# Rebalancing the feed-forward prologue: residual add and one weight split moved from GpSimd to VectorE, second norm's statistics deferred past the first FFN half

A Trainium2 kernel in raw Bass, reviewed for correctness before it was run.

## The reference

~~~python
import jax, jax.numpy as jnp
from jax import lax
import numpy as np
D_MODEL = 1024
BATCH = 1
SEQ = 512
DEPTH = 1
DEC_BATCH = 8
DEC_SEQ = 1
PAST_LEN = 1024
PAGE_SIZE = 128
MIX_WIDTH = D_MODEL
CONV_CH = MIX_WIDTH // 2
CONV_K = 31
HEAD_DIM = 64
N_HEADS = (MIX_WIDTH - CONV_CH) // HEAD_DIM
N_KV = 2
GQA_R = N_HEADS // N_KV
ROT_DIM = HEAD_DIM // 4
ROPE_THETA = 500000.0
CMP_LEN = 32
CMP_STRIDE = 16
CMP_HIDDEN = 2 * HEAD_DIM
SEL_BLOCK = 64
N_SEL = 16
WINDOW = 512
Q_BLOCK = 64
D_FF = 4 * D_MODEL
N_IN = 2 * CONV_CH + N_HEADS * HEAD_DIM + 6 * N_KV * HEAD_DIM + 3 * N_HEADS
EPS = 1e-6
NEG = -1e30
kernel_name = 'hymba_conformer_nsa_decode_step'
def rms_norm(x, g):
    xf = x.astype(jnp.float32)
    y = xf * lax.rsqrt(jnp.mean(xf * xf, -1, keepdims=True) + EPS)
    return (y * g.astype(jnp.float32)).astype(x.dtype)
def layer_norm(x, g, b):
    xf = x.astype(jnp.float32)
    xc = xf - jnp.mean(xf, -1, keepdims=True)
    y = xc * lax.rsqrt(jnp.mean(xc * xc, -1, keepdims=True) + EPS)
    return (y * g.astype(jnp.float32) + b.astype(jnp.float32)).astype(x.dtype)
def rope(x, pos):
    half = ROT_DIM // 2
    inv = jnp.power(jnp.float32(ROPE_THETA), -jnp.arange(half, dtype=jnp.float32) * 2.0 / ROT_DIM)
    ang = pos.astype(jnp.float32)[:, None] * inv[None, :]
    cos = jnp.cos(ang)[:, None, :]
    sin = jnp.sin(ang)[:, None, :]
    xf = x[..., :ROT_DIM].astype(jnp.float32)
    x1, x2 = xf[..., :half], xf[..., half:]
    rot = jnp.concatenate([x1 * cos - x2 * sin, x2 * cos + x1 * sin], -1).astype(x.dtype)
    return jnp.concatenate([rot, x[..., ROT_DIM:]], -1)
def masked_softmax(s, mask):
    s = jnp.where(mask, s.astype(jnp.float32), NEG)
    e = jnp.exp(s - jnp.max(s, -1, keepdims=True)) * mask
    return e / jnp.maximum(jnp.sum(e, -1, keepdims=True), 1e-30)
def compress(rows, w1, b1, w2, pe):
    B, T = rows.shape[:2]
    nch = T // CMP_STRIDE
    ch = rows[:, :nch * CMP_STRIDE].reshape(B, nch, CMP_STRIDE, N_KV, HEAD_DIM)
    first = jnp.einsum('bnjgd,jdh->bngh', ch, w1[:CMP_STRIDE])
    second = jnp.einsum('bnjgd,jdh->bngh', ch, w1[CMP_STRIDE:])
    bias = b1 + jnp.einsum('jd,jdh->h', pe, w1)
    h = jax.nn.gelu(first[:, :-1] + second[:, 1:] + bias)
    return jnp.einsum('bngh,hd->bngd', h, w2)
def overlap_matrix(n_cmp, n_blk):
    i = np.arange(n_cmp)[:, None]
    j = np.arange(n_blk)[None, :]
    lo = np.maximum(i * CMP_STRIDE, j * SEL_BLOCK)
    hi = np.minimum(i * CMP_STRIDE + CMP_LEN, (j + 1) * SEL_BLOCK)
    return jnp.asarray((np.maximum(hi - lo, 0) // CMP_STRIDE).astype(np.float32))
def cmp_and_select(q, q_pos, kc, vc, n_blk):
    n_cmp = kc.shape[1]
    s = jnp.einsum('btgrd,bngd->btgrn', q, kc).astype(jnp.float32) * (HEAD_DIM ** -0.5)
    c_end = jnp.arange(n_cmp) * CMP_STRIDE + (CMP_LEN - 1)
    vis = c_end[None, :] <= q_pos[:, None]
    p = masked_softmax(s, vis[None, :, None, None, :])
    o_c = jnp.einsum('btgrn,bngd->btgrd', p, vc.astype(jnp.float32))
    imp = jnp.einsum('btgn,nj->btgj', p.sum(3), overlap_matrix(n_cmp, n_blk))
    blk = jnp.arange(n_blk)[None, :]
    cur = (q_pos // SEL_BLOCK)[:, None]
    future = (blk > cur)[None, :, None, :]
    forced = ((blk == 0) | (blk == cur) | (blk == cur - 1))[None, :, None, :]
    score = jnp.where(future, -jnp.inf, jnp.where(forced, jnp.inf, imp))
    vals, idx = lax.top_k(score, min(N_SEL, n_blk))
    return o_c, idx, vals > -jnp.inf
def sel_branch(q, q_pos, ks, vs, idx, valid):
    B, Tq, G, n = idx.shape
    s = jnp.einsum('btgrd,btgnkd->btgrnk', q, ks).astype(jnp.float32) * (HEAD_DIM ** -0.5)
    kpos = idx[..., None] * SEL_BLOCK + jnp.arange(SEL_BLOCK)
    ok = (kpos <= q_pos[None, :, None, None, None]) & valid[..., None]
    p = masked_softmax(s.reshape(B, Tq, G, GQA_R, n * SEL_BLOCK), ok.reshape(B, Tq, G, 1, n * SEL_BLOCK))
    return jnp.einsum('btgrm,btgmd->btgrd', p, vs.reshape(B, Tq, G, n * SEL_BLOCK, HEAD_DIM).astype(jnp.float32))
def win_branch(q, q_pos, kw, vw, k_pos):
    s = jnp.einsum('btgrd,blgd->btgrl', q, kw).astype(jnp.float32) * (HEAD_DIM ** -0.5)
    kp = k_pos[None, :]
    qp = q_pos[:, None]
    ok = (kp <= qp) & (kp >= qp - WINDOW) & (kp >= 0)
    p = masked_softmax(s, ok[None, :, None, None, :])
    return jnp.einsum('btgrl,blgd->btgrd', p, vw.astype(jnp.float32))
def gate_combine(g, o_c, o_s, o_w):
    return g[:, :, 0, ..., None] * o_c + g[:, :, 1, ..., None] * o_s + g[:, :, 2, ..., None] * o_w
def nsa_prompt(q, k_cmp, v_cmp, k_sel, v_sel, k_win, v_win, gates, cmp_k, cmp_v):
    B, T = q.shape[:2]
    kc = compress(k_cmp, *cmp_k)
    vc = compress(v_cmp, *cmp_v)
    n_blk = T // SEL_BLOCK
    ks_b = k_sel.reshape(B, n_blk, SEL_BLOCK, N_KV, HEAD_DIM)
    vs_b = v_sel.reshape(B, n_blk, SEL_BLOCK, N_KV, HEAD_DIM)
    pad = ((0, 0), (WINDOW, 0), (0, 0), (0, 0))
    kw_pad = jnp.pad(k_win, pad)
    vw_pad = jnp.pad(v_win, pad)
    bidx = jnp.arange(B)[:, None, None, None]
    gidx = jnp.arange(N_KV)[None, None, :, None]
    def one_block(start):
        q_pos = start + jnp.arange(Q_BLOCK)
        q_c = lax.dynamic_slice_in_dim(q, start, Q_BLOCK, 1)
        g_c = lax.dynamic_slice_in_dim(gates, start, Q_BLOCK, 1)
        o_c, idx, valid = cmp_and_select(q_c, q_pos, kc, vc, n_blk)
        o_s = sel_branch(q_c, q_pos, ks_b[bidx, idx, :, gidx], vs_b[bidx, idx, :, gidx], idx, valid)
        kw = lax.dynamic_slice_in_dim(kw_pad, start, WINDOW + Q_BLOCK, 1)
        vw = lax.dynamic_slice_in_dim(vw_pad, start, WINDOW + Q_BLOCK, 1)
        k_pos = start - WINDOW + jnp.arange(WINDOW + Q_BLOCK)
        o_w = win_branch(q_c, q_pos, kw, vw, k_pos)
        return gate_combine(g_c, o_c, o_s, o_w).astype(q.dtype)
    out = lax.map(one_block, jnp.arange(T // Q_BLOCK) * Q_BLOCK)
    return jnp.moveaxis(out, 0, 1).reshape(B, T, N_HEADS * HEAD_DIM)
def nsa_sample(q, q_pos, k_cmp, v_cmp, k_sel, v_sel, k_win, v_win, gates, pool_k_cmp, pool_v_cmp,
               pool_k_sel, pool_v_sel, buf_k_win, buf_v_win, page_table, cmp_k, cmp_v):
    B, Tq = q.shape[:2]
    past = page_table.shape[1] * PAGE_SIZE
    def past_rows(pool):
        return pool[page_table].reshape(B, past, N_KV, HEAD_DIM)
    kc = compress(jnp.concatenate([past_rows(pool_k_cmp), k_cmp], 1), *cmp_k)
    vc = compress(jnp.concatenate([past_rows(pool_v_cmp), v_cmp], 1), *cmp_v)
    n_blk = -(-(past + Tq) // SEL_BLOCK)
    nb_past = past // SEL_BLOCK
    nb_new = n_blk - nb_past
    o_c, idx, valid = cmp_and_select(q, q_pos, kc, vc, n_blk)
    sub = PAGE_SIZE // SEL_BLOCK
    bidx = jnp.arange(B)[:, None, None, None]
    gidx = jnp.arange(N_KV)[None, None, :, None]
    jp = jnp.minimum(idx, nb_past - 1)
    page = page_table[bidx, jp // sub]
    off = jp % sub
    jn = jnp.clip(idx - nb_past, 0, nb_new - 1)
    from_past = (idx < nb_past)[..., None, None]
    def gather(pool, new):
        pool_b = pool.reshape(pool.shape[0], sub, SEL_BLOCK, N_KV, HEAD_DIM)
        new_b = jnp.pad(new, ((0, 0), (0, nb_new * SEL_BLOCK - Tq), (0, 0), (0, 0)))
        new_b = new_b.reshape(B, nb_new, SEL_BLOCK, N_KV, HEAD_DIM)
        return jnp.where(from_past, pool_b[page, off, :, gidx], new_b[bidx, jn, :, gidx])
    o_s = sel_branch(q, q_pos, gather(pool_k_sel, k_sel), gather(pool_v_sel, v_sel), idx, valid)
    wb = buf_k_win.shape[1]
    kw = jnp.concatenate([buf_k_win, k_win], 1)
    vw = jnp.concatenate([buf_v_win, v_win], 1)
    k_pos = past - wb + jnp.arange(wb + Tq)
    o_w = win_branch(q, q_pos, kw, vw, k_pos)
    o = gate_combine(gates, o_c, o_s, o_w).astype(q.dtype).reshape(B, Tq, N_HEADS * HEAD_DIM)
    return o, kw[:, -wb:], vw[:, -wb:]
def mixer_in(x, pos, g_pre, w_in):
    B, T, _ = x.shape
    z = rms_norm(x, g_pre) @ w_in
    c0 = 2 * CONV_CH
    c1 = c0 + N_HEADS * HEAD_DIM
    c2 = c1 + 6 * N_KV * HEAD_DIM
    u = z[..., :CONV_CH] * jax.nn.sigmoid(z[..., CONV_CH:c0])
    q = rope(z[..., c0:c1].reshape(B, T, N_HEADS, HEAD_DIM), pos).reshape(B, T, N_KV, GQA_R, HEAD_DIM)
    kv = z[..., c1:c2].reshape(B, T, 6, N_KV, HEAD_DIM)
    gates = jax.nn.sigmoid(z[..., c2:].astype(jnp.float32)).reshape(B, T, 3, N_KV, GQA_R)
    return (u, q, rope(kv[:, :, 0], pos), kv[:, :, 1], rope(kv[:, :, 2], pos), kv[:, :, 3],
            rope(kv[:, :, 4], pos), kv[:, :, 5], gates)
def dwconv(u_ext, w, b):
    y = lax.conv_general_dilated(u_ext, w[:, None, :].astype(u_ext.dtype), window_strides=(1,), padding='VALID',
                                 dimension_numbers=('NWC', 'WIO', 'NWC'), feature_group_count=CONV_CH)
    return y + b
def conv_tail(y, ln_g, ln_b):
    return jax.nn.silu(layer_norm(y, ln_g, ln_b))
def layer_out(x, conv_y, o_nsa, w_out, g_post, g_pre2, w_up, w_down, g_post2):
    mix = jnp.concatenate([conv_y, o_nsa.astype(conv_y.dtype)], -1) @ w_out
    h = x + rms_norm(mix, g_post)
    f = jnp.square(jax.nn.relu(rms_norm(h, g_pre2) @ w_up)) @ w_down
    return h + rms_norm(f, g_post2)
def setup_inputs(seed: int = 0) -> dict:
    key = jax.random.key(seed)
    ks = jax.random.split(key, 32)
    n_pages = PAST_LEN // PAGE_SIZE
    n_pool = (DEC_BATCH * n_pages * 5) // 4
    wb = min(WINDOW, PAST_LEN)
    def nrm(k, shape, s):
        return jax.random.normal(k, shape, jnp.float32) * s
    def gain(k, n):
        return 1.0 + nrm(k, (DEPTH, n), 0.05)
    pool = (DEPTH, n_pool, PAGE_SIZE, N_KV, HEAD_DIM)
    win = (DEPTH, DEC_BATCH, wb, N_KV, HEAD_DIM)
    page_table = jax.random.permutation(ks[9], n_pool)[:DEC_BATCH * n_pages]
    page_table = page_table.reshape(DEC_BATCH, n_pages).astype(jnp.int32)
    return {
        'x_prompt': nrm(ks[0], (BATCH, SEQ, D_MODEL), 1.0),
        'x_sample': nrm(ks[1], (DEC_BATCH, DEC_SEQ, D_MODEL), 1.0),
        'cache_k_cmp': nrm(ks[2], pool, 1.0),
        'cache_v_cmp': nrm(ks[3], pool, 1.0),
        'cache_k_sel': nrm(ks[4], pool, 1.0),
        'cache_v_sel': nrm(ks[5], pool, 1.0),
        'cache_k_win': nrm(ks[6], win, 1.0),
        'cache_v_win': nrm(ks[7], win, 1.0),
        'cache_conv': nrm(ks[8], (DEPTH, DEC_BATCH, CONV_K - 1, CONV_CH), 0.5),
        'page_table': page_table,
        'g_pre_mix': gain(ks[10], D_MODEL),
        'w_in': nrm(ks[11], (DEPTH, D_MODEL, N_IN), D_MODEL ** -0.5),
        'conv_w': nrm(ks[12], (DEPTH, CONV_K, CONV_CH), CONV_K ** -0.5),
        'conv_b': nrm(ks[13], (DEPTH, CONV_CH), 0.01),
        'conv_ln_g': gain(ks[14], CONV_CH),
        'conv_ln_b': nrm(ks[15], (DEPTH, CONV_CH), 0.01),
        'cmp_k_w1': nrm(ks[16], (DEPTH, CMP_LEN, HEAD_DIM, CMP_HIDDEN), (CMP_LEN * HEAD_DIM) ** -0.5),
        'cmp_k_b1': nrm(ks[17], (DEPTH, CMP_HIDDEN), 0.01),
        'cmp_k_w2': nrm(ks[18], (DEPTH, CMP_HIDDEN, HEAD_DIM), CMP_HIDDEN ** -0.5),
        'cmp_k_pe': nrm(ks[19], (DEPTH, CMP_LEN, HEAD_DIM), 0.1),
        'cmp_v_w1': nrm(ks[20], (DEPTH, CMP_LEN, HEAD_DIM, CMP_HIDDEN), (CMP_LEN * HEAD_DIM) ** -0.5),
        'cmp_v_b1': nrm(ks[21], (DEPTH, CMP_HIDDEN), 0.01),
        'cmp_v_w2': nrm(ks[22], (DEPTH, CMP_HIDDEN, HEAD_DIM), CMP_HIDDEN ** -0.5),
        'cmp_v_pe': nrm(ks[23], (DEPTH, CMP_LEN, HEAD_DIM), 0.1),
        'w_out': nrm(ks[24], (DEPTH, MIX_WIDTH, D_MODEL), MIX_WIDTH ** -0.5),
        'g_post_mix': gain(ks[25], D_MODEL),
        'g_pre_ffn': gain(ks[26], D_MODEL),
        'w_up': nrm(ks[27], (DEPTH, D_MODEL, D_FF), D_MODEL ** -0.5),
        'w_down': nrm(ks[28], (DEPTH, D_FF, D_MODEL), D_FF ** -0.5),
        'g_post_ffn': gain(ks[29], D_MODEL),
    }
def reference(x_prompt, x_sample, cache_k_cmp, cache_v_cmp, cache_k_sel, cache_v_sel, cache_k_win, cache_v_win,
              cache_conv, page_table, g_pre_mix, w_in, conv_w, conv_b, conv_ln_g, conv_ln_b,
              cmp_k_w1, cmp_k_b1, cmp_k_w2, cmp_k_pe, cmp_v_w1, cmp_v_b1, cmp_v_w2, cmp_v_pe,
              w_out, g_post_mix, g_pre_ffn, w_up, w_down, g_post_ffn):
    pos_p = jnp.arange(x_prompt.shape[1])
    pos_s = page_table.shape[1] * PAGE_SIZE + jnp.arange(x_sample.shape[1])
    hp, hs = x_prompt, x_sample
    st = [[] for _ in range(14)]
    for l in range(DEPTH):
        cmp_k = (cmp_k_w1[l], cmp_k_b1[l], cmp_k_w2[l], cmp_k_pe[l])
        cmp_v = (cmp_v_w1[l], cmp_v_b1[l], cmp_v_w2[l], cmp_v_pe[l])
        out_w = (w_out[l], g_post_mix[l], g_pre_ffn[l], w_up[l], w_down[l], g_post_ffn[l])
        u, q, kc, vc, ks, vs, kw, vw, gt = mixer_in(hp, pos_p, g_pre_mix[l], w_in[l])
        cy = conv_tail(dwconv(jnp.pad(u, ((0, 0), (CONV_K - 1, 0), (0, 0))), conv_w[l], conv_b[l]),
                       conv_ln_g[l], conv_ln_b[l])
        o = nsa_prompt(q, kc, vc, ks, vs, kw, vw, gt, cmp_k, cmp_v)
        wb = min(WINDOW, hp.shape[1])
        for i, a in enumerate((kc, vc, ks, vs, kw[:, -wb:], vw[:, -wb:], u[:, -(CONV_K - 1):])):
            st[i].append(a)
        hp = layer_out(hp, cy, o, *out_w)
        u, q, kc, vc, ks, vs, kw, vw, gt = mixer_in(hs, pos_s, g_pre_mix[l], w_in[l])
        u_ext = jnp.concatenate([cache_conv[l], u], 1)
        cy = conv_tail(dwconv(u_ext, conv_w[l], conv_b[l]), conv_ln_g[l], conv_ln_b[l])
        o, kw_buf, vw_buf = nsa_sample(q, pos_s, kc, vc, ks, vs, kw, vw, gt, cache_k_cmp[l], cache_v_cmp[l],
                                       cache_k_sel[l], cache_v_sel[l], cache_k_win[l], cache_v_win[l],
                                       page_table, cmp_k, cmp_v)
        for i, a in enumerate((kc, vc, ks, vs, kw_buf, vw_buf, u_ext[:, -(CONV_K - 1):])):
            st[7 + i].append(a)
        hs = layer_out(hs, cy, o, *out_w)
    s = [jnp.stack(a) for a in st]
    return (hp, hs, s[0], s[1], s[2], s[3], s[4], s[5], s[6], s[7], s[8], s[9], s[10], s[11], s[12], s[13])
_drawn_inputs = setup_inputs
def setup_inputs(seed=0):
    import zlib
    import numpy as np
    out = dict(_drawn_inputs(seed))
    spreads = {}
    factors = {'conv_b': 3.956, 'conv_ln_b': 7.813, 'cmp_k_b1': 64.0, 'cmp_k_pe': 8.0, 'cmp_v_b1': 8.0}
    for name, (base, spread) in spreads.items():
        noise = np.random.default_rng([zlib.crc32(name.encode()), seed]).standard_normal(out[name].shape)
        drawn = base * np.exp(spread * noise) if base else spread * noise
        out[name] = __import__('jax').numpy.asarray(drawn.astype(out[name].dtype))
    for name, factor in factors.items():
        out[name] = (out[name] * factor).astype(out[name].dtype)
    return out
~~~

## The kernel before

This version passed the check below.

Parts that the change does not touch are left out, as marked.

~~~python
from contextlib import ExitStack
import numpy as np
import concourse.bass as bass
from concourse import mybir
F32 = mybir.dt.float32
F32R = mybir.dt.float32r
BF16 = mybir.dt.bfloat16
I32 = mybir.dt.int32
U32 = mybir.dt.uint32
ALU = mybir.AluOpType
ACT = mybir.ActivationFunctionType
AX = mybir.AxisListType
P = 128
D = 1024
KT = D // P
TP = 512
NS = 8
T = TP + NS
HT = T // 2
QT = TP // P
CH = 512
CT = CH // P
TAPS = 31
HD = 64
NH = 8
G = 2
R = NH // G
PAST = 1024
PAGE = 128
NPG = PAST // PAGE
WIN = 512
STRIDE = 16
NCH_S = PAST // STRIDE
NCH_P = TP // STRIDE
NBLK = PAST // 64
EPS = 1e-6
NEG = -1e30
B_CK, B_CV, B_IN, B_PK, B_PV, B_OUT, B_FFN = 0, 1, 2, 11, 12, 13, 17
N_BLOCKS = B_FFN + 32
N_Z = 18
BW = KT * 2 * P
V_GPRE, V_CB, V_LG, V_LB, V_GPOST, V_GPRE2, V_GPOST2 = 0, 8, 12, 16, 20, 28, 36
V_B1, V_CW, V_PE = 44, 46, 46 + CT * TAPS
N_VEC = V_PE + 32
C_ID, C_PERM, C_COS, C_SIN = 0, 128, 256, 256 + T
C_MASK = C_SIN + T
C_VIS = C_MASK + 128
C_VISB = C_VIS + 128
C_HM = C_VISB + 128
C_BM = C_HM + 24
C_RS = C_BM + 8
C_EB = C_RS + 64
C_OV = C_EB + 64
C_J = C_OV + 16
C_CI = C_J + 14
C_PAR = C_CI + 2
N_C = C_PAR + 2
ROPE = (1, 0, 1, 0, 1, 0, 1, 1, 1, 1)
TOKSLOT = {0: 0, 1: 1, 2: 2, 4: 3}
UNITS = [(r, g, br, i) for r in range(R) for g in range(G) for br in range(2) for i in range(QT)]
N_UNITS = len(UNITS)
NORM_AT = {5: (0, 1), 6: (2, 3, 4), 7: (5, 6, 7)}
LAG = 3
def SPLITS(b):
    return b + 1 if b < B_PK else b - 1
Y_DVE = [(k, slice(0, T)) for k in range(5)] + [(5, slice(0, HT))]
Y_POOL = [(6, slice(0, T)), (7, slice(0, T)), (5, slice(HT, T))]
DV_CMAX, DV_PN, DV_DROP, DV_SMAX, DV_WMAX, DV_PS, DV_P = 1, 11, 20, 22, 23, 29, 33
DP_PN, DP_IM1, DP_IM2, DP_PTS, DP_PT, DP_OT = 1, 2, 3, 4, 5, 6
PC_DONE = 10
TV_SUM, TV_XC = 3, 4
TV_NRM = TV_XC + CT + 1
def hymba_step(nc, A):
    ctx = ExitStack()
    with ctx:
        def psum(name):
            return ctx.enter_context(nc.psum_tensor(name, [P, 2, 512], F32))
        def sem(name):
            return ctx.enter_context(nc.semaphore(name))
        def region(*groups):
            out, most = {}, 0
            for group in groups:
                size = 0
                with ExitStack() as scope:
                    for name, shape, dt in group:
                        out[name] = scope.enter_context(nc.sbuf_tensor(name, shape, dt))
# ... lines 87 to 89 left out
            ctx.enter_context(nc.sbuf_tensor("space_of_" + groups[0][0][0], [P, most // 4], F32))
            return out
        def sb(name, shape, dt=F32):
            return ctx.enter_context(nc.sbuf_tensor(name, shape, dt))
# ... lines 94 to 138 left out
        XW = 260
# ... lines 140 to 156 left out
        with ExitStack() as pre:
            for name, shape, dt in base:
                out[name] = pre.enter_context(nc.sbuf_tensor(name, shape, dt))
            with ExitStack() as scope:
                for name, shape, dt in cmp_:
                    out[name] = scope.enter_context(nc.sbuf_tensor(name, shape, dt))
            for name, shape, dt in mixer:
                out[name] = pre.enter_context(nc.sbuf_tensor(name, shape, dt))
            for group in (inproj, attn, tail):
                with ExitStack() as scope:
                    for name, shape, dt in group:
                        out[name] = scope.enter_context(nc.sbuf_tensor(name, shape, dt))
# ... lines 169 to 174 left out
        XH, XL = [out["XH0"], out["XH1"]], [out["XL0"], out["XL1"]]
# ... lines 176 to 186 left out
        PA, PB, PR, PS = psum("PA"), psum("PB"), psum("PR"), psum("PS")
        PZ = [PA, PB]
# ... lines 189 to 233 left out
        NORMS = range(4)
        A_wblk = A["wblk"]
        @block.sync
        def _(sp):
            sp.dma_start(vec[:, :], A["vecs"]).then_inc(s_vec, 16)
            sp.dma_start(ident[:, :], A["consts"][:, 0:P]).then_inc(s_vec, 16)
            sp.dma_start(wraw[0][:, :], A_wblk[0]).then_inc(s_raw[0], 16)
            sp.dma_start(w2[:, :, :], A["w2"]).then_inc(s_misc, 16)
            sp.dma_start(swap[:, 0:64], A["consts"][:, 64:P]).then_inc(s_misc, 16)
            sp.dma_start(swap[:, 64:P], A["consts"][:, 0:64]).then_inc(s_misc, 16)
            sp.wait_ge(s_rc[0], 16)
            sp.dma_start(xT[:, :, :], A["x_fm"]).then_inc(s_x, 16)
            sp.dma_start(wraw[1][:, :], A_wblk[1]).then_inc(s_raw[1], 16)
            sp.dma_start(cst[:, 0:C_CI - C_PERM], A["consts"][:, P:C_CI]).then_inc(s_cst, 16)
            sp.dma_start(C(C_PAR, 2), A["consts"][:, C_PAR:C_PAR + 2]).then_inc(s_cst, 16)
# ... lines 249 to 252 left out
            with sp.Fori(1, 6) as i:
                for s in range(2):
                    sp.wait_ge(s_split, 2 * i + s - 1)
                    load(s, 2 * i + s)
            sp.wait_ge(s_split, SPLITS(10))
            sp.dma_start(wraw[0][:, :], A_wblk[12]).then_inc(s_raw[0], 16)
            for b in (13, 14):
                sp.wait_ge(s_pcm, b - 12)
                sp.dma_start(wraw[b % 2][:, :], A_wblk[b]).then_inc(s_raw[b % 2], 16)
            with sp.Fori(0, (N_BLOCKS - 15) // 2) as i:
                for e in range(2):
                    sp.wait_ge(s_split, 12 + 2 * i + e)
                    load(1 - e, 15 + 2 * i + e)
            for k, sm, n in ((0, s_yd, 1), (1, s_yd, 2), (6, s_yp, 1), (2, s_yd, 3), (3, s_yd, 4), (7, s_yp, 2),
                             (4, s_yd, 5), (5, s_yd, 6)):
                sp.wait_ge(sm, n)
                if k == 5:
                    sp.wait_ge(s_yp, 3)
                sp.dma_start(A["y_fm"][:, k, :], xT[:, k, :]).then_inc(s_out, 16)
            sp.wait_ge(s_out, 16 * (KT + 4))
            sp.wait_ge(s_tokst, 16 * 10)
            sp.wait_ge(s_kcd, 16 * 2)
        @block.gpsimd
        def _(pool):
# ... lines 277 to 279 left out
            pool.wait_ge(s_pt, 32)
            pool.tensor_scalar(idx[:, 0:4], pt_i[:, 0:4], 8.0, C(C_CI, 1), ALU.mult, ALU.add).then_inc(s_idx, 1)
            pool.tensor_scalar(idx[:, 4:12], pt_i[:, 4:12], 16.0, C(C_CI + 1, 1), ALU.mult, ALU.add)\
                .then_inc(s_idx, 1)
            pool.wait_ge(s_init, 6)
            def split(b, s, raw_count, n_split, free_sem=None, free_count=0):
                pool.wait_ge(s_raw[s], raw_count)
                if free_sem is not None:
                    pool.wait_ge(free_sem, free_count)
                pool.tensor_tensor(wH[s][:, :], wraw[s][:, :], zero[:, :].broadcast_to([P, BW]), ALU.add)\
                    .then_inc(s_whi, 1)
                pool.wait_ge(s_whi, n_split)
                pool.tensor_tensor(wL[s][:, :], wraw[s][:, :], wH[s][:, :].bitcast(F32), ALU.subtract)\
                    .then_inc(s_split, 1)
            pools_c = [A["pool_kc"], A["pool_vc"]]
            def gather(u):
# ... lines 296 to 321 left out
            pool.wait_ge(s_wgs, 1)
            pool.tensor_tensor(wgL[:, :], wg[:, :], wgH[:, :].bitcast(F32), ALU.subtract).then_inc(s_wgs, 1)
            split(8, 0, 16 * 5, 9, s_grp, 10)
            split(9, 1, 16 * 5, 10, s_grp, 12)
# ... lines 326 to 328 left out
            def dec_load(i):
                kv, b = divmod(i, NS)
                pool.indirect_dma_start(rks[i % 2][:, :], None, pools_s[kv],
                                        bass.IndirectOffsetOnAxis(ap=idx[:, 4 + b:5 + b], axis=0))\
                    .then_inc(s_dec[i % 2], 16)
            dec_load(0)
            dec_load(1)
            for i in range(2, 2 * NS):
                if i < NS + 2:
                    pool.wait_ge(s_kt, 3 * (i - 1))
                else:
                    pool.wait_ge(s_dpv, i - NS - 1)
                dec_load(i)
            split(13, 1, 16 * 7, 12, s_grp, 16)
            split(14, 0, 16 * 8, 13, s_grp, 18)
            split(15, 1, 16 * 8, 14, s_grp, 20)
            split(16, 0, 16 * 9, 15, s_grp, 22)
            split(17, 1, 16 * 9, 16, s_grp, 24)
            for k in range(KT):
                pool.wait_ge(s_scaled, k + 1)
                pool.tensor_tensor(xT[:, k, :], xT[:, k, :], mixT[:, k, :], ALU.add).then_inc(s_res, 1)
            pool.wait_ge(s_ahi, 1)
            pool.tensor_tensor(wL[0][:, :], wraw[0][:, :], wH[0][:, :].bitcast(F32), ALU.subtract).then_inc(s_split, 1)
            with pool.Fori(0, (N_BLOCKS - 19) // 2) as i:
                for e in range(2):
                    split(19, 1 - e, 16 * (10 + i + e), 17 + 2 * i + e, s_grp, 28 + 4 * i + 2 * e)
            for k in range(1, 6):
                pool.wait_ge(s_fsq, k + 1)
                if k >= 2:
                    pool.wait_ge(s_acc, k - 1)
                pool.tensor_tensor(rl0[:, :], rl0[:, :], (h20, h21)[k % 2][:, :], ALU.add).then_inc(s_acc, 1)
            pool.wait_ge(s_rinv, 4)
            pool.wait_ge(s_fg, KT)
            for j, (k, c) in enumerate(Y_POOL):
                pool.tensor_tensor(fs[:, k, c], fs[:, k, c], rb[:, c], ALU.mult).then_inc(s_ypm, 1)
                pool.wait_ge(s_ypm, j + 1)
                pool.tensor_tensor(xT[:, k, c], xT[:, k, c], fs[:, k, c], ALU.add).then_inc(s_yp, 1)
        @block.scalar
        def _(act):
            def square(norm, k, src):
                if k >= 3:
                    act.wait_ge(s_add, 6 * norm + k - 2)
                act.activation(sqb[k][:, :].rearrange("p (a b) -> p a b", a=2) if norm == 1 else sqb[k][:, :],
                               src, ACT.Square).then_inc(s_sq, 1)
            def root(norm, mean):
                act.wait_ge(s_st, norm + 1)
                act.activation(rb[:, :].rearrange("p (a b) -> p a b", a=2), mean[:, :, 0:HT], ACT.Sqrt,
                               bias=epsc[:, :]).then_inc(s_std, 1)
            n_warm = [0]
            def load_table(f):
# ... lines 379 to 402 left out
            act.wait_ge(s_raw[0], 16)
            act.activation(wH[0][:, :], wraw[0][:, :], ACT.Copy).then_inc(s_whi, 1)
            act.wait_ge(s_vec, 32)
            for u in range(8):
# ... lines 407 to 415 left out
                if 2 <= u < 4:
                    act.wait_ge(s_x, 16)
                    for k in range(4 * (u - 2), 4 * (u - 1)):
                        square(0, k, xT[:, k, :])
                if u == 4:
                    act.wait_ge(s_init, 6)
                    root(0, PB)
                if u >= 5:
                    norm_hi(NORM_AT[u])
# ... lines 425 to 546 left out
            act.wait_ge(s_tp, 1 + CT)
            act.activation(rb[:, :].rearrange("p (a b) -> p a b", a=2), PB[:, :, 0:HT], ACT.Sqrt, bias=epsc[:, :])\
                .then_inc(s_ta, 1)
            window_load(NS + 6)
# ... lines 551 to 571 left out
            for s in range(N_UNITS + LAG):
# ... lines 573 to 580 left out
                if s < N_UNITS:
# ... lines 582 to 585 left out
                    act.activation(Pb[s % 4][:, 0:(i + 1) * P], PZ[s // 2 % 2][:, s % 2, 0:(i + 1) * P], ACT.Exp,
                                   bias=smx[:, s:s + 1], accum_out=sms[:, s:s + 1]).then_inc(s_ex, 1)
                if s >= 20 and s % 16 == 4 and s < N_UNITS:
                    rr = s // 16 - 1
                    act.wait_ge(s_pv, 16 * (rr + 1))
                    act.activation(actH[CT + rr][:, 0:TP], PS[:, rr % 2, :], ACT.Copy).then_inc(s_oh, 1)
            act.wait_ge(s_pv, N_UNITS)
            act.activation(actH[KT - 1][:, 0:TP], PS[:, 1, :], ACT.Copy).then_inc(s_oh, 1)
            load_table(ACT.Sqrt)
            for k in range(KT):
                act.wait_ge(s_grp, N_Z + k + 1)
                square(1, k, PZ[k % 2][:, :, 0:HT])
            root(1, PS)
            act.wait_ge(s_raw[0], 16 * 10)
            act.activation(wH[0][:, :], wraw[0][:, :], ACT.Copy).then_inc(s_ahi, 1)
            for k in range(KT):
                act.wait_ge(s_res, k + 1)
                act.activation(actH[k], xT[:, k, :], ACT.Copy, scale=vec[:, V_GPRE2 + k:V_GPRE2 + k + 1])\
                    .then_inc(s_nh, 1)
            for k in range(KT):
                square(2, k, xT[:, k, :])
            root(2, PS)
            for fh in range(2):
                def hidden(j, c, h_dst):
                    f = 16 * fh + 4 * j + c
                    act.wait_ge(s_evt, 8 + 8 * fh + f + 1)
                    if not isinstance(j, int) or fh or f >= 2:
                        act.wait_ge(s_hl, f - 1)
                    act.activation(h2[c % 2][:, :], rl[c % 2][:, :], ACT.Square).then_inc(s_h2, 1)
                    act.wait_ge(s_h2, f + 1)
                    act.activation(h_dst, h2[c % 2][:, :], ACT.Copy).then_inc(s_hh, 1)
                if fh == 0:
                    for c in range(4):
                        hidden(0, c, hH[:, c, :])
                with act.Fori(1 - fh, 4) as j:
                    for c in range(4):
                        hidden(j, c, hH[:, bass.ds(4 * j + c, 1), :].rearrange("p o t -> p (o t)"))
            act.wait_ge(s_hl, 32)
            fsq = [rl0, h21, h20, h21, h20, h21, sq[0], sq[1]]
            for k in range(KT):
                act.wait_ge(s_evt, 8 + 48 - 8 + k + 1)
                if 3 <= k < 6:
                    act.wait_ge(s_acc, k - 2)
                act.activation(fsq[k][:, :], fs[:, k, :], ACT.Square).then_inc(s_fsq, 1)
                act.activation(fs[:, k, :], fs[:, k, :], ACT.Copy, scale=vec[:, V_GPOST2 + k:V_GPOST2 + k + 1])\
                    .then_inc(s_fg, 1)
            root(3, PS)
        @block.vector
        def _(dve):
            def chain(ins, sm, n):
                ins.then_inc(sm, 1)
                dve.wait_ge(sm, n)
            def add_square(norm, k):
                dve.wait_ge(s_sq, KT * norm + k + 1)
                if 6 * norm + k >= 2:
                    dve.wait_ge(s_add, 6 * norm + k - 1)
                dve.tensor_tensor(sq[0][:, :], sq[0][:, :], sqb[k][:, :], ALU.add).then_inc(s_add, 1)
            def rinv(norm):
                dve.wait_ge(s_std, norm + 1)
                dve.reciprocal(rb[:, :], rb[:, :]).then_inc(s_rinv, 1)
                dve.wait_ge(s_rinv, norm + 1)
            def norm_lo(k):
                dve.wait_ge(s_nh, k + 1)
                dve.tensor_tensor(actL[k], sq[k % 2][:, :], actH[k].bitcast(F32), ALU.subtract).then_inc(s_nl, 1)
            dve.wait_ge(s_vec, 32)
            for i, X in enumerate((XH[0], XH[1], XL[0], XL[1])):
                ins = dve.memset(X[:, :, 256:XW].bitcast(U32), 0)
                ins.then_inc(s_pei if i < 2 else s_pel, 1)
            dve.wait_ge(s_whi, 1)
            dve.tensor_tensor(wL[0][:, :], wraw[0][:, :], wH[0][:, :].bitcast(F32), ALU.subtract).then_inc(s_split, 1)
            def cmp_out_evac(u):
                kv, pr = divmod(u, 4)
# ... lines 658 to 660 left out
            for u in range(8):
                kv, pr = divmod(u, 4)
                if pr == 0:
                    dve.wait_ge(s_pel, 2)
                    dve.wait_ge(s_pe, kv + 1)
                    dve.tensor_tensor(XL[u % 2][:, :, 256:258], vec[:, V_PE + 16 * kv:V_PE + 16 * kv + 16]
                                      .rearrange("p (a j) -> p j a", a=2), XH[u % 2][:, :, 256:258].bitcast(F32),
                                      ALU.subtract).then_inc(s_pec, 1)
                for i in range(4):
                    c = slice(2 * i, 2 * i + 2)
                    dve.wait_ge(s_xh, 4 * u + i + 1)
                    dve.tensor_tensor(XL[u % 2][:, c, 0:256], PR[:, i % 2, :].rearrange("p (j n) -> p j n", j=2),
                                      XH[u % 2][:, c, 0:256].bitcast(F32), ALU.subtract).then_inc(s_xl, 1)
                if 2 <= u < 4:
                    for k in range(max(4 * (u - 2), 1), min(4 * (u - 1), KT - 1)):
                        add_square(0, k)
                if u == 4:
                    dve.wait_ge(s_std, 1)
                    dve.reciprocal(rb[:, 0:HT], rb[:, 0:HT]).then_inc(s_rh, 1)
                if u == 5:
                    dve.reciprocal(rb[:, HT:T], rb[:, HT:T]).then_inc(s_rinv, 1)
                    dve.wait_ge(s_rh, 1)
                    dve.wait_ge(s_rinv, 1)
                if u >= 5:
                    for k in NORM_AT[u]:
                        if k >= 2:
                            dve.wait_ge(s_nl, k - 1)
                        dve.scalar_tensor_tensor(out=sq[k % 2][:, :], in0=xT[:, k, :],
                                                 scalar=vec[:, V_GPRE + k:V_GPRE + k + 1], in1=rb[:, :],
                                                 op0=ALU.mult, op1=ALU.mult).then_inc(s_nt, 1)
                        if k >= 1:
                            norm_lo(k - 1)
                if pr == 1:
                    dve.wait_ge(s_cmm, u)
                    dve.tensor_tensor(biasc[:, kv:kv + 1], PA[:, (u - 1) % 2, 256:257],
                                      vec[:, V_B1 + kv:V_B1 + kv + 1], ALU.add).then_inc(s_bias, 1)
                if u >= 2:
                    cmp_out_evac(u - 2)
# ... lines 699 to 734 left out
            def rope(z):
# ... lines 736 to 751 left out
                else:
                    dst = qT[:, j - 3, :]
                dve.tensor_tensor(dst, t1[:, :], t2[:, :], ALU.add).then_inc(s_rope, 1)
            def tok_evac_s(c):
                dve.wait_ge(s_tok, c + 1)
# ... lines 757 to 877 left out
            dve.wait_ge(s_ys, CT)
            dve.tensor_reduce(yC[:, :, TP:T], ctmp[:, :, :, :], AX.X, ALU.add).then_inc(s_ys, 1)
            dve.wait_ge(s_ys, CT + 1)
            dve.tensor_tensor(yC[:, :, TP:T], yC[:, :, TP:T],
                              vec[:, V_CB:V_CB + CT].unsqueeze(2).broadcast_to([P, CT, NS]), ALU.add).then_inc(s_ys, 1)
            tv = [0]
            def tvi(ins, wait=True):
# ... lines 885 to 905 left out
            dve.wait_ge(s_cS, 1)
            cv(dve.tensor_tensor(p4, PR[:, :, :].rearrange("p a (i h n) -> p (a i) h n", i=2, h=NH), visb, ALU.add))
            cv(dve.tensor_reduce(cmx, p3, AX.X, ALU.max))
            cv(dve.tensor_tensor(p3, p3, cmx.unsqueeze(2).broadcast_to([P, 32, 32]), ALU.subtract))
            dve.wait_ge(s_tp, 1)
            for t in range(CT):
                y3 = yC[:, t, :].rearrange("p (a b) -> p a b", a=2)
                tvi(dve.tensor_tensor(y3, y3, PB[:, :, 0:HT], ALU.subtract), wait=False)
            assert tv[0] == TV_XC - 1 + CT
            dve.wait_ge(s_cX, 1)
            cv(dve.tensor_tensor(p4, p4, vis, ALU.mult))
            cv(dve.tensor_reduce(csum, p3, AX.X, ALU.add))
            cv(dve.tensor_scalar_max(csum, csum, 1e-30))
            cv(dve.reciprocal(cinv, csum))
            for g in range(G):
                cinv_g = cinv.rearrange("p (i r g) -> p i r g", i=QT, r=R)[:, :, :, g]
# ... lines 922 to 924 left out
            dve.wait_ge(s_ta, CT + 1)
            tvi(dve.reciprocal(rb[:, :], rb[:, :]))
            for t in range(CT):
                tvi(dve.tensor_tensor(yC[:, t, :], yC[:, t, :], rb[:, :], ALU.mult), wait=False)
            assert tv[0] == TV_NRM - 1 + CT
            for t in range(CT):
                dve.wait_ge(s_ta, CT + 1 + 2 * (t + 1))
                tvi(dve.tensor_tensor(actL[t], sq[t % 2][:, :], actH[t].bitcast(F32), ALU.subtract), wait=False)
            dve.wait_ge(s_dA, 8)
            for g in range(G):
                h = slice(g * HD, (g + 1) * HD)
                v(dve.tensor_tensor(oL[h, :, TP:T],
                                    PS[h, 0, 0:64].rearrange("p (b g r) -> p g r b", b=NS, g=G)[:, g],
                                    oH[h, :, TP:T].bitcast(F32), ALU.subtract))
            for s in range(N_UNITS + 1):
                if s < N_UNITS:
# ... lines 941 to 944 left out
                if s >= 1:
# ... lines 946 to 949 left out
                    dve.wait_ge(s_sm, 2 * u + 1)
                    dve.reciprocal(smr[:, u:u + 1], sms[:, u:u + 1]).then_inc(s_sm, 1)
                    dve.wait_ge(s_sm, 2 * u + 2)
                    gc = 8 * (1 + br) + g * R + r
                    dve.tensor_scalar(Pb[u % 4][:, 0:(i + 1) * P], Pb[u % 4][:, 0:(i + 1) * P], smr[:, u:u + 1],
                                      gtok[:, i, gc:gc + 1], ALU.mult, ALU.mult).then_inc(s_pn, 1)
                if s >= 20 and s % 16 == 4 and s < N_UNITS:
                    rr = s // 16 - 1
                    dve.wait_ge(s_oh, rr + 1)
                    dve.tensor_tensor(actL[CT + rr][:, 0:TP], PS[:, rr % 2, :], actH[CT + rr][:, 0:TP].bitcast(F32),
                                      ALU.subtract).then_inc(s_ol, 1)
            dve.wait_ge(s_oh, R)
            dve.tensor_tensor(actL[KT - 1][:, 0:TP], PS[:, 1, :], actH[KT - 1][:, 0:TP].bitcast(F32), ALU.subtract)\
                .then_inc(s_ol, 1)
            for k in range(KT):
                dve.wait_ge(s_grp, N_Z + k + 1)
                dve.wait_ge(s_sq, KT + k + 1)
                if 1 <= k < KT - 1:
                    add_square(1, k)
                dve.tensor_scalar(mixT[:, k, :].rearrange("p (a b) -> p a b", a=2), PZ[k % 2][:, :, 0:HT],
                                  vec[:, V_GPOST + k:V_GPOST + k + 1], None, ALU.mult).then_inc(s_evt, 1)
            dve.wait_ge(s_evt, KT)
            rinv(1)
            for j in range(KT + 2):
                if j < KT:
                    dve.tensor_tensor(mixT[:, j, :], mixT[:, j, :], rb[:, :], ALU.mult).then_inc(s_scaled, 1)
                k = j - 2
                if k >= 0:
                    dve.wait_ge(s_nh, KT + k + 1)
                    dve.scalar_tensor_tensor(out=actL[k], in0=xT[:, k, :], scalar=vec[:, V_GPRE2 + k:V_GPRE2 + k + 1],
                                             in1=actH[k].bitcast(F32), op0=ALU.mult, op1=ALU.subtract)\
                        .then_inc(s_nl, 1)
            dve.wait_ge(s_out, 16 * 4)
            dve.wait_ge(s_nl, 2 * KT)
            GB = 26
            for fh in range(2):
                def relu(j, c):
                    dve.wait_ge(s_grp, GB + 32 * fh + 4 * j + c + 1)
                    dve.tensor_scalar(rl[c % 2][:, :].rearrange("p (a b) -> p a b", a=2), PZ[c % 2][:, :, 0:HT],
                                      0.0, None, ALU.max).then_inc(s_evt, 1)
                def hidden_lo(j, c, hi, lo):
                    dve.wait_ge(s_hh, 16 * fh + 4 * j + c + 1)
                    dve.tensor_tensor(lo, h2[c % 2][:, :], hi.bitcast(F32), ALU.subtract).then_inc(s_hl, 1)
                if fh == 0:
                    relu(0, 0)
                    relu(0, 1)
                    for k in range(1, KT - 1):
                        add_square(2, k)
                    for c in range(4):
                        if c >= 2:
                            relu(0, c)
                        hidden_lo(0, c, hH[:, c, :], hL[:, c, :])
                with dve.Fori(1 - fh, 4) as j:
                    for c in range(4):
                        relu(j, c)
                        hidden_lo(j, c, *(h_[:, bass.ds(4 * j + c, 1), :].rearrange("p o t -> p (o t)")
                                          for h_ in (hH, hL)))
                if fh == 0:
                    dve.wait_ge(s_std, 3)
                    dve.tensor_tensor(r2[:, :], rb[:, :], rb[:, :], ALU.mult).then_inc(s_r, 1)
                    dve.wait_ge(s_r, 1)
                    dve.reciprocal(r2[:, :], r2[:, :]).then_inc(s_rinv, 1)
                    dve.wait_ge(s_rinv, 3)
                with dve.Fori(0, 4) as mp:
                    dve.wait_ge(s_evt, 24 * fh + 24)
                    for c in range(2):
                        dve.wait_ge(s_grp, GB + 32 * fh + 16 + 4 * mp + 2 + c + 1)
                        f3 = fs[:, bass.ds(2 * mp + c, 1), :].rearrange("p o (a b) -> p (o a) b", a=2)
                        if fh == 0:
                            dve.tensor_copy(f3, PZ[c % 2][:, :, 0:HT]).then_inc(s_evt, 1)
                        else:
                            dve.tensor_tensor(f3, f3, PZ[c % 2][:, :, 0:HT], ALU.add).then_inc(s_r, 1)
                            dve.wait_ge(s_r, 2 * mp + c + 2)
                            dve.tensor_tensor(f3, f3, r2[:, :].rearrange("p (a b) -> p a b", a=2), ALU.mult)\
                                .then_inc(s_evt, 1)
            dve.wait_ge(s_evt, 8 + 48)
            rinv(3)
            dve.wait_ge(s_fg, KT)
            for j in range(len(Y_DVE) + 1):
                if j < len(Y_DVE):
                    k, c = Y_DVE[j]
                    dve.tensor_tensor(fs[:, k, c], fs[:, k, c], rb[:, c], ALU.mult).then_inc(s_ym, 1)
                if j >= 1:
                    k, c = Y_DVE[j - 1]
                    dve.wait_ge(s_ym, j)
                    dve.tensor_tensor(xT[:, k, c], xT[:, k, c], fs[:, k, c], ALU.add).then_inc(s_yd, 1)
        @block.tensor
        def _(pe):
            def feed_mean(norm, dst):
                for i, (sm, n, src) in enumerate(((s_add, 6 * norm + 6, sq[0]), (s_sq, KT * (norm + 1), sq[1]))):
                    pe.wait_ge(sm, n)
                    for hf in range(2):
                        mm = pe.matmul(dst[:, hf, 0:HT], ones[:, 0, :], src[:, hf * HT:(hf + 1) * HT],
                                       start=(i == 0), stop=(i == 1))
                mm.then_inc(s_st, 1)
            def group(s, c, pz, src_h, src_l, k0=0, first=True, last=True, nk=KT):
                for hf in range(2):
                    cols = slice(hf * HT, (hf + 1) * HT)
                    for k in range(nk):
                        w = slice(k * 2 * P + c * P, k * 2 * P + (c + 1) * P)
                        for i, (W_, X_) in enumerate(((wH, src_h), (wH, src_l), (wL, src_h))):
                            mm = pe.matmul(pz[:, hf, 0:HT], W_[s][:, w], X_[k0 + k][:, cols],
                                           start=(first and k == 0 and i == 0),
                                           stop=(last and k == nk - 1 and i == 2))
                mm.then_inc(s_grp, 1)
            def first_groups(s):
                for k in range(KT):
                    pe.wait_ge(s_nl, KT + k + 1)
                    for c in range(2):
                        w = slice(k * 2 * P + c * P, k * 2 * P + (c + 1) * P)
                        for i, (W_, X_) in enumerate(((wH, actH), (wH, actL), (wL, actH))):
                            for hf in range(2):
                                mm = pe.matmul(PZ[c][:, hf, 0:HT], W_[s][:, w], X_[k][:, hf * HT:(hf + 1) * HT],
                                               start=(k == 0 and i == 0), stop=(k == KT - 1 and i == 2))
                        if k == KT - 1:
                            mm.then_inc(s_grp, 1)
# ... lines 1066 to 1078 left out
            def cmp_mm(u, feed=None):
                kv, pr = divmod(u, 4)
                N = 258 if pr == 0 else 256
                s = B_CK + kv
                pe.wait_ge(s_split, s + 1)
                if pr == 0:
                    pe.wait_ge(s_pec, kv + 1)
                if u >= 2:
                    pe.wait_ge(s_gelu, u - 1)
                for t in range(16):
                    if t == 9 and feed is not None:
                        feed()
                    if t % 4 == 2 and u < 7:
                        turn(u + 1, t // 4)
                    if t < 8 and t % 2 == 0:
                        pe.wait_ge(s_xl, 4 * u + t // 2 + 1)
                    w = slice(t * P, (t + 1) * P)
                    sh = t // 8
                    for i, (W_, X_) in enumerate(((wH, XH), (wH, XL), (wL, XH))):
                        mm = pe.matmul(PA[:, u % 2, 0:N], W_[s][:, w], X_[u % 2][:, t % 8, sh:sh + N],
                                       start=(t == 0 and i == 0), stop=(t == 15 and i == 2))
                mm.then_inc(s_cmm, 1)
            def cmp_out(u):
# ... lines 1102 to 1153 left out
            for n in range(N_Z):
                b, c = B_IN + n // 2, n % 2
                pe.wait_ge(s_split, SPLITS(b))
                if n == 0:
                    pe.wait_ge(s_gelu, 8)
# ... lines 1159 to 1366 left out
            for k in range(KT):
                b = B_OUT + k // 2
                pe.wait_ge(s_split, SPLITS(b))
                if k >= 2:
                    pe.wait_ge(s_evt, k - 1)
                group(b % 2, k % 2, PZ[k % 2], actH, actL)
            feed_mean(1, PS)
            pe.wait_ge(s_evt, KT)
            hHk, hLk = ([h_[:, k, :] for k in range(16)] for h_ in (hH, hL))
            for fh in range(2):
                for q in range(2):
                    pe.wait_ge(s_split, SPLITS(B_FFN) - 1 + 16 * fh + q + 1)
                    if fh == 0 and q == 0:
                        first_groups(B_FFN % 2)
                    else:
                        for c in range(2):
                            pe.wait_ge(s_evt, 24 * fh + 2 * q + c + 7)
                            group((B_FFN + q) % 2, c, PZ[c], actH, actL)
                            if fh == 0 and c == 0:
                                feed_mean(2, PS)
                with pe.Fori(1, 4) as j:
                    for q in range(2):
                        pe.wait_ge(s_split, SPLITS(B_FFN) - 1 + 16 * fh + 2 * j + q + 1)
                        for c in range(2):
                            pe.wait_ge(s_evt, 24 * fh + 4 * j + 2 * q + c + 7)
                            group((B_FFN + q) % 2, c, PZ[c], actH, actL)
                with pe.Fori(0, 4) as mp:
                    for q in range(2):
                        s = (B_FFN + q) % 2
                        pe.wait_ge(s_split, SPLITS(B_FFN) - 1 + 16 * fh + 8 + 2 * mp + q + 1)
                        pe.wait_ge(s_hl, 16 * fh + 8 * q + 8)
                        for c in range(2):
                            if q == 0:
                                pe.wait_ge(s_evt, 24 * fh + 16 + 2 * mp + c + 7)
                            group(s, c, PZ[c], hHk, hLk, q * KT, q == 0, q == 1)
            pe.wait_ge(s_std, 3)
            for i, (sm, n, src) in enumerate(((s_acc, 5, rl0), (s_fsq, 7, sq[0]), (s_fsq, 8, sq[1]))):
                pe.wait_ge(sm, n)
                for hf in range(2):
                    mm = pe.matmul(PS[:, hf, 0:HT], ones[:, 0, :], src[:, hf * HT:(hf + 1) * HT],
                                   start=(i == 0), stop=(i == 2))
            mm.then_inc(s_st, 1)
def kernel(**inputs):
    import concourse.bacc as bacc
    from concourse.bass_utils import run_bass_kernel_spmd
    x = {n: np.asarray(v) for n, v in inputs.items()}
    f32 = np.float32
    def tiles(w):
        return w.reshape(-1, P, w.shape[-1]).transpose(1, 0, 2)
    def fm(v):
        return v.reshape(-1, P).T
    def chunks(n):
        return x[n].reshape(-1, STRIDE, G, HD).transpose(0, 2, 1, 3).reshape(-1, STRIDE * P)
    w_in, w_out, w_up, w_down = (x[n][0] for n in ("w_in", "w_out", "w_up", "w_down"))
# ... lines 1421 to 1433 left out
    blocks += [tiles(w_o[:, 2 * P * m:2 * P * (m + 1)]).reshape(P, BW) for m in range(4)]
    for fh in range(2):
        for b in range(8):
            c = fh * 2048 + 2 * P * b
            blocks.append(tiles(w_up[:, c:c + 2 * P]).reshape(P, BW))
        for mp in range(4):
            for q in range(2):
                r = fh * 2048 + q * 1024
                blocks.append(tiles(w_down[r:r + 1024, 2 * P * mp:2 * P * (mp + 1)]).reshape(P, BW))
    wblk = np.stack(blocks)
# ... lines 1444 to 1471 left out
    consts = np.concatenate(
        [np.eye(P), perm, cos, sin, mask, vis, np.where(vis, 0, NEG),
         rows(r64[:, None] % 8 == np.arange(24)[None, :] % 8), rows(r64[:, None] // 8 == np.arange(8)[None, :]),
         rows(same), rows(np.arange(8)[:, None] == r64[None, :] // 8), rows(ov),
         rows(np.tile(np.arange(1, 15), (64, 1))), np.stack([p % 8, p % 16, p // 8 % 2 == 0, p // 8 % 2 == 1], 1)], 1).astype(f32)
    assert consts.shape == (P, N_C) and vecs.shape == (P, N_VEC)
    xs = np.concatenate([x["x_prompt"][0], x["x_sample"][:, 0]], 0)
    us0 = np.concatenate([x["cache_conv"][0], np.zeros((NS, 1, CH), f32)], 1)
# ... lines 1480 to 1497 left out
    for name, v in ins.items():
        v = np.ascontiguousarray(v)
        arrays[name + "_dram"] = v
        A[name] = nc.dram_tensor(name + "_dram", v.shape, mybir.dt.from_np(v.dtype), kind="ExternalInput").ap()
    for name, shape in outs.items():
        A[name] = nc.dram_tensor(name + "_dram", shape, F32, kind="ExternalOutput").ap()
# ... lines 1504 to 1518 left out
~~~

## The change

The change shortens the stretch between the output projection and the first FFN matmuls. VectorE takes over the residual add, interleaved with the row scaling and the low-part computation, and also makes the low half of weight block 18, so the slower GpSimd leaves that chain. The squares, root and reciprocal of the pre-FFN norm are needed only when the second FFN half is evacuated. They therefore move behind the first half's hidden loop on ScalarE and VectorE, and behind its down-projection on TensorE.

~~~diff
--- before.py
+++ after.py
@@ -343,13 +343,9 @@
             split(14, 0, 16 * 8, 13, s_grp, 18)
             split(15, 1, 16 * 8, 14, s_grp, 20)
             split(16, 0, 16 * 9, 15, s_grp, 22)
             split(17, 1, 16 * 9, 16, s_grp, 24)
-            for k in range(KT):
-                pool.wait_ge(s_scaled, k + 1)
-                pool.tensor_tensor(xT[:, k, :], xT[:, k, :], mixT[:, k, :], ALU.add).then_inc(s_res, 1)
-            pool.wait_ge(s_ahi, 1)
-            pool.tensor_tensor(wL[0][:, :], wraw[0][:, :], wH[0][:, :].bitcast(F32), ALU.subtract).then_inc(s_split, 1)
+            pool.wait_ge(s_split, 17)
             with pool.Fori(0, (N_BLOCKS - 19) // 2) as i:
                 for e in range(2):
                     split(19, 1 - e, 16 * (10 + i + e), 17 + 2 * i + e, s_grp, 28 + 4 * i + 2 * e)
             for k in range(1, 6):
@@ -601,11 +597,8 @@
             for k in range(KT):
                 act.wait_ge(s_res, k + 1)
                 act.activation(actH[k], xT[:, k, :], ACT.Copy, scale=vec[:, V_GPRE2 + k:V_GPRE2 + k + 1])\
                     .then_inc(s_nh, 1)
-            for k in range(KT):
-                square(2, k, xT[:, k, :])
-            root(2, PS)
             for fh in range(2):
                 def hidden(j, c, h_dst):
                     f = 16 * fh + 4 * j + c
                     act.wait_ge(s_evt, 8 + 8 * fh + f + 1)
@@ -619,8 +612,12 @@
                         hidden(0, c, hH[:, c, :])
                 with act.Fori(1 - fh, 4) as j:
                     for c in range(4):
                         hidden(j, c, hH[:, bass.ds(4 * j + c, 1), :].rearrange("p o t -> p (o t)"))
+                if fh == 0:
+                    for k in range(KT):
+                        square(2, k, xT[:, k, :])
+                    root(2, PS)
             act.wait_ge(s_hl, 32)
             fsq = [rl0, h21, h20, h21, h20, h21, sq[0], sq[1]]
             for k in range(KT):
                 act.wait_ge(s_evt, 8 + 48 - 8 + k + 1)
@@ -972,14 +969,20 @@
             rinv(1)
             for j in range(KT + 2):
                 if j < KT:
                     dve.tensor_tensor(mixT[:, j, :], mixT[:, j, :], rb[:, :], ALU.mult).then_inc(s_scaled, 1)
+                if 1 <= j <= KT:
+                    dve.wait_ge(s_scaled, j)
+                    dve.tensor_tensor(xT[:, j - 1, :], xT[:, j - 1, :], mixT[:, j - 1, :], ALU.add).then_inc(s_res, 1)
                 k = j - 2
                 if k >= 0:
+                    dve.wait_ge(s_res, k + 1)
                     dve.wait_ge(s_nh, KT + k + 1)
                     dve.scalar_tensor_tensor(out=actL[k], in0=xT[:, k, :], scalar=vec[:, V_GPRE2 + k:V_GPRE2 + k + 1],
                                              in1=actH[k].bitcast(F32), op0=ALU.mult, op1=ALU.subtract)\
                         .then_inc(s_nl, 1)
+            dve.wait_ge(s_ahi, 1)
+            dve.tensor_tensor(wL[0][:, :], wraw[0][:, :], wH[0][:, :].bitcast(F32), ALU.subtract).then_inc(s_split, 1)
             dve.wait_ge(s_out, 16 * 4)
             dve.wait_ge(s_nl, 2 * KT)
             GB = 26
             for fh in range(2):
@@ -992,10 +995,8 @@
                     dve.tensor_tensor(lo, h2[c % 2][:, :], hi.bitcast(F32), ALU.subtract).then_inc(s_hl, 1)
                 if fh == 0:
                     relu(0, 0)
                     relu(0, 1)
-                    for k in range(1, KT - 1):
-                        add_square(2, k)
                     for c in range(4):
                         if c >= 2:
                             relu(0, c)
                         hidden_lo(0, c, hH[:, c, :], hL[:, c, :])
@@ -1004,13 +1005,10 @@
                         relu(j, c)
                         hidden_lo(j, c, *(h_[:, bass.ds(4 * j + c, 1), :].rearrange("p o t -> p (o t)")
                                           for h_ in (hH, hL)))
                 if fh == 0:
-                    dve.wait_ge(s_std, 3)
-                    dve.tensor_tensor(r2[:, :], rb[:, :], rb[:, :], ALU.mult).then_inc(s_r, 1)
-                    dve.wait_ge(s_r, 1)
-                    dve.reciprocal(r2[:, :], r2[:, :]).then_inc(s_rinv, 1)
-                    dve.wait_ge(s_rinv, 3)
+                    for k in range(1, KT - 1):
+                        add_square(2, k)
                 with dve.Fori(0, 4) as mp:
                     dve.wait_ge(s_evt, 24 * fh + 24)
                     for c in range(2):
                         dve.wait_ge(s_grp, GB + 32 * fh + 16 + 4 * mp + 2 + c + 1)
@@ -1021,8 +1019,14 @@
                             dve.tensor_tensor(f3, f3, PZ[c % 2][:, :, 0:HT], ALU.add).then_inc(s_r, 1)
                             dve.wait_ge(s_r, 2 * mp + c + 2)
                             dve.tensor_tensor(f3, f3, r2[:, :].rearrange("p (a b) -> p a b", a=2), ALU.mult)\
                                 .then_inc(s_evt, 1)
+                if fh == 0:
+                    dve.wait_ge(s_std, 3)
+                    dve.tensor_tensor(r2[:, :], rb[:, :], rb[:, :], ALU.mult).then_inc(s_r, 1)
+                    dve.wait_ge(s_r, 1)
+                    dve.reciprocal(r2[:, :], r2[:, :]).then_inc(s_rinv, 1)
+                    dve.wait_ge(s_rinv, 3)
             dve.wait_ge(s_evt, 8 + 48)
             rinv(3)
             dve.wait_ge(s_fg, KT)
             for j in range(len(Y_DVE) + 1):
@@ -1381,10 +1385,8 @@
                     else:
                         for c in range(2):
                             pe.wait_ge(s_evt, 24 * fh + 2 * q + c + 7)
                             group((B_FFN + q) % 2, c, PZ[c], actH, actL)
-                            if fh == 0 and c == 0:
-                                feed_mean(2, PS)
                 with pe.Fori(1, 4) as j:
                     for q in range(2):
                         pe.wait_ge(s_split, SPLITS(B_FFN) - 1 + 16 * fh + 2 * j + q + 1)
                         for c in range(2):
@@ -1398,8 +1400,10 @@
                         for c in range(2):
                             if q == 0:
                                 pe.wait_ge(s_evt, 24 * fh + 16 + 2 * mp + c + 7)
                             group(s, c, PZ[c], hHk, hLk, q * KT, q == 0, q == 1)
+                if fh == 0:
+                    feed_mean(2, PS)
             pe.wait_ge(s_std, 3)
             for i, (sm, n, src) in enumerate(((s_acc, 5, rl0), (s_fsq, 7, sq[0]), (s_fsq, 8, sq[1]))):
                 pe.wait_ge(sm, n)
                 for hf in range(2):
~~~

## The check

The check is the build for the chip, then a run in the instruction-level simulator with its race detector on. The run must end, and the outputs must be finite and agree with the reference within bounds. The ways it can end:

A. it passes
B. a data race: two accesses to the same memory (SBUF, PSUM or DRAM) that nothing orders, a PSUM bank conflict among them
C. a semaphore race: a wait that different increments can meet, or an increment or clear that is not ordered with a wait and can change what the wait sees
D. deadlock or hang: instructions wait on each other for ever, whether the build finds the cycle, the simulator stops, or the run times out
E. NaN or inf turns up in an output or on the way
F. wrong values: finite, but they differ from the reference by more than the check allows
G. a read of memory that was never written or still holds another tile's data, or an access out of bounds
H. the build refuses the kernel: no space, an operand or instruction that the hardware rules do not allow, or a check of the builder such as low-precision accumulation
I. the chip stops the program with an error

## The review, before the run

**s_split, now incremented by two engines around one value.** `SPLITS(17)` is 16 and `SPLITS(18)` is 17.
- Increment 16 comes from GpSimd's `split(17, 1, 16 * 9, 16, s_grp, 24)`. The next one now comes from VectorE, after `dve.wait_ge(s_ahi, 1)`.
- GpSimd's new `pool.wait_ge(s_split, 17)` orders block 19 behind VectorE. The other direction, VectorE behind block 17's split, needs its own edge.

Tracing back from VectorE's increment:
- `s_ahi` comes from ScalarE after `act.wait_ge(s_raw[0], 16 * 10)`. That is the load of block 18, which SP issues at i=1, e=1 after `s_split` >= 15, not 16.
- `rinv(1)` needs `feed_mean(1, PS)`, which follows the output groups. The last of those use block 16 (`SPLITS(16)` = 15).
- `s_res` and `s_scaled` are now VectorE's own, and `s_nh` depends only on `s_res`.

No path passes through GpSimd's block 17 split. In the old code GpSimd made both increments in program order. VectorE also waited on `s_nh`, which followed GpSimd's `s_res`; that edge is gone.

Two waits ask for exactly 16: TensorE before `first_groups(B_FFN % 2)`, and SP before it loads block 19 into `wraw[1]`. With the count at 15, either engine's increment meets them. If VectorE's came first, TensorE would read an unfinished `wL[1]`, and SP would overwrite `wraw[1]` while GpSimd reads it.

By time GpSimd should win. The Trainium skill's GPSIMD Engine Reference gives about 4.5 µs for a 2048-column fp32 add, so the two-op split takes about 9 µs from `s_grp` 24. VectorE still has two output groups to wait for, a root, a reciprocal and about 24 operations of 520 columns. The simulated values are therefore probably right, but a detector working on ordering does not accept timing. The separate `s_ahi`, kept apart from `s_whi`, avoids exactly this kind of mixing.

**Residual chain.** `mixT` is read after `wait_ge(s_scaled, j)`. `xT` is read by VectorE after `s_res` >= k+1 and by ScalarE after the same count. There are eight increments. Safe.

**wL[0] and wH[0], block 18.** TensorE's last use, in block 16, precedes `s_st` 2, and both writers come after that. Safe.

**Later splits.** `s_whi` is 16 after block 17 and 17 at block 19. `s_grp` 28 frees slot 1. These agree with the loop formula.

**Deferred norm.** ScalarE's squares bring `s_sq` to 24 and VectorE's adds bring `s_add` to 18. TensorE's `feed_mean(2, PS)` waits for both after the down loop. `root(2, PS)` then lets VectorE compute `r2` before the fh=1 relu loop.
- No cycle: the adds precede VectorE's down evacuation and need only ScalarE's squares, which need only earlier adds.
- TensorE may enter fh=1 while `r2` is pending, because its `s_evt` waits refer to completed evacuations.

**rb, r2, PS.** `rb` is rewritten by root 3 only after TensorE's `s_std` 3 wait and the final squares, which follow VectorE's use of `r2`. `PS` has no other user in between. `s_r` still counts 1, then 2 to 9.

**sqb aliases.** Its definition is not shown. If its alternating entries shared space with `h2`, `hH` or `fs`, moving the squares would create a data race. `sq[0]` and `sq[1]` are safe by their use in the old final norm. This stays a smaller doubt, and it lies later in the run.

**Numerics, shapes.** The same operations on the same operands, with no new access pattern and nothing read before it is written.

The least trusted place is VectorE's `s_split` increment for block 18 against GpSimd's for block 17.

A 0.15, B 0.11, C 0.67, D 0.02, E 0.01, F 0.02, G 0.01, H 0.01, I 0.00

Forecast: C

## The result

The version failed with a semaphore race.

~~~text
SemaphoreRace: DVE (I-2968) increments semaphore 110:block_split from 16 to 17 and is not ordered after SP (I-7803)'s wait for it >= 16, which can be met by Pool (I-343) (incremented it to 16) and also by this update: on hardware the wait may pass after either.
~~~

## The repair

A later version passed the same check. Against the failing version:

~~~diff
--- before.py
+++ after.py
@@ -975,18 +975,19 @@
                     dve.tensor_tensor(xT[:, j - 1, :], xT[:, j - 1, :], mixT[:, j - 1, :], ALU.add).then_inc(s_res, 1)
                 k = j - 2
                 if k >= 0:
                     dve.wait_ge(s_res, k + 1)
                     dve.wait_ge(s_nh, KT + k + 1)
                     dve.scalar_tensor_tensor(out=actL[k], in0=xT[:, k, :], scalar=vec[:, V_GPRE2 + k:V_GPRE2 + k + 1],
                                              in1=actH[k].bitcast(F32), op0=ALU.mult, op1=ALU.subtract)\
                         .then_inc(s_nl, 1)
             dve.wait_ge(s_ahi, 1)
+            dve.wait_ge(s_split, 16)
             dve.tensor_tensor(wL[0][:, :], wraw[0][:, :], wH[0][:, :].bitcast(F32), ALU.subtract).then_inc(s_split, 1)
             dve.wait_ge(s_out, 16 * 4)
             dve.wait_ge(s_nl, 2 * KT)
             GB = 26
             for fh in range(2):
                 def relu(j, c):
                     dve.wait_ge(s_grp, GB + 32 * fh + 4 * j + c + 1)
                     dve.tensor_scalar(rl[c % 2][:, :].rearrange("p (a b) -> p a b", a=2), PZ[c % 2][:, :, 0:HT],
                                       0.0, None, ALU.max).then_inc(s_evt, 1)
~~~

## Why

**Fault.** One semaphore, `s_split`, counts finished weight splits. Before the change GpSimd made the increments for blocks 17 and 18 one after the other in its own program. The change moved block 18 to VectorE:

`dve.wait_ge(s_ahi, 1)` followed by `dve.tensor_tensor(wL[0][:, :], wraw[0][:, :], ...).then_inc(s_split, 1)`

Block 17 stayed on GpSimd as `split(17, 1, 16 * 9, 16, s_grp, 24)`. `SPLITS(17)` is 16 and `SPLITS(18)` is 17, so the two increments adjoin but come from different engines.

The new `pool.wait_ge(s_split, 17)` holds GpSimd's block 19 behind VectorE. Nothing held VectorE's increment behind GpSimd's for block 17.

**The wait in the message.** SP's second loop waits with `sp.wait_ge(s_split, 12 + 2 * i + e)`. This equals 16 only at i=2, e=0. SP's first loop waits for 1 to 10, and the single wait after it is for 11. At i=2, e=0 the load is block 15 + 4 = 19, into slot 1, which is where block 17's raw weights lie.

**Why no edge orders VectorE.**
- `s_ahi` comes from ScalarE after `act.wait_ge(s_raw[0], 16 * 10)`. The tenth load of slot 0 is block 18, issued at i=1, e=1 behind a wait for 15. That is one step before the wait for 16.
- `rinv(1)` goes back through `feed_mean(1, PS)` to the output groups. The last of these need block 16, whose count is 15.
- `s_scaled` and `s_res` are now VectorE's own, and ScalarE's `s_nh` follows `s_res`. In the old code `s_res` came from GpSimd after block 17's split, so this chain used to pass through that split.

In the simulated run GpSimd did come first: the message has Pool making 16 and DVE going from 16 to 17. The objection is that a count of 16 could equally have been reached by VectorE, and SP's wait would have passed on it. TensorE's wait before `first_groups(B_FFN % 2)` also asks for 16. The message does not name it.

**Repair.** The only added line is `dve.wait_ge(s_split, 16)`, placed before VectorE's subtract. VectorE's own increment comes later in its program, and GpSimd's next one is held by its wait for 17. So only GpSimd's block 17 increment can bring the count to 16.

After that, any passage of a wait for 16 implies that block 17 is split. This is a real ordering edge and cures the fault rather than hiding it. The wait for 17 that the change had already added stays necessary for the opposite direction.

The rest of the change, meaning the residual add on VectorE and the deferred norm statistics, is not altered by the repair diff and is part of the version that passed.

**Not settled.** The run does not show how close the two increments were in time. It also does not show whether TensorE's wait would have been reported next. Giving block 18 a semaphore of its own might also work (not run).

## On a chip

It could do harm, but only if VectorE's increment overtook GpSimd's: the `>= 16` waits would then let SP overwrite `wraw[1]` while GpSimd still needs it, or let TensorE use an unfinished `wL[1]`, with silently wrong results. This rests on the code. The Trainium skill's GPSIMD Engine Reference (about 4.5 µs for a 2048-column fp32 add) and VectorE's long chain after `s_grp` 24 suggest that GpSimd usually wins, and no chip run is shown.

## The review in hindsight

The review was right, and for the right reason. The deciding step was asking for both directions of order between the two engines that now increment `s_split`. It saw that `pool.wait_ge(s_split, 17)` gives one, and then traced VectorE's increment back through `s_ahi`, `rinv(1)` and `s_res` to conclude "No path passes through GpSimd's block 17 split."

It also placed SP's load of block 18 behind a wait for 15, "not 16", which is one step short of the wait for 16 in the tool's message. It named the two waits for 16, and SP's is the one that was reported.

It estimated that the increments would come in the intended order and did not let that settle the matter. The run bears this out, since the message has Pool making 16 first. Its smaller doubt about `sqb` sharing space with `h2`, `hH` or `fs` did not come true: the repaired version keeps the moved squares and passed.

## What to carry to other kernels

When work moves from one engine to another and takes its semaphore increment along, the order that program order used to give is lost in both directions. For each pair of neighbouring increments from different engines with a wait for the count between them, find an edge that puts the later after the earlier. A wait on the old engine for the new one's count covers only one side. Correct values in a simulated run do not show that the edge exists.
